# Two-layer hybrid transformer step: attention, gated convolution and routed experts

A Trainium2 kernel in raw Bass, and a series of changes to it. Each change is traced through the code, then its result is given.

The kernel runs 512 sample tokens and 128 prompt tokens through two layers: the first mixes tokens by attention, the second by a gated convolution, and each then adds the output of experts chosen by product keys. SP streams weight chunks into the four buffers of RW; ScalarE copies each, except the modulation chunks, into SH, GpSimd writes the remainder into SL, and TensorE sums three products per chunk. In `experts`, 128 blocks of experts are computed densely for 480 sample tokens, while GpSimd gathers single expert rows into ROWS for the other 160 tokens and VectorE consumes them as picks. Many SBUF names share bytes: SC, ROWS, GB[0] and GL lie in BIG, and AW[1] lies in SK. Counted semaphores order the five engines, so each reuse of a buffer or PSUM bank by another engine rests on a wait.

## The inputs

The reference program's inputs, by name, type and shape:

~~~text
x_prompt: float32 [1, 128, 1024]
x_sample: float32 [1, 512, 1024]
cache_k: float32 [1, 1, 128, 4, 64]
cache_v: float32 [1, 1, 128, 4, 64]
c: float32 [1, 1024]
c_ctx: float32 [1024]
w_ada: float32 [2, 1024, 6144]
b_ada: float32 [2, 6144]
norm_mix: float32 [2, 1024]
norm_ffn: float32 [2, 1024]
norm_final: float32 [1024]
w_qkv: float32 [1, 1024, 1536]
q_gain: float32 [1, 64]
k_gain: float32 [1, 64]
w_o: float32 [1, 1024, 1024]
w_bcx: float32 [1, 1024, 3072]
conv_w: float32 [1, 3, 1024]
conv_b: float32 [1, 1024]
w_conv_out: float32 [1, 1024, 1024]
w_pq: float32 [2, 1024, 2048]
sub_keys: float32 [2, 8, 2, 128, 128]
u_exp: float32 [2, 16384, 1024]
v_exp: float32 [2, 16384, 1024]
~~~

## The kernel

This version passes the check below. Parts that the changes do not touch are left out, as marked.

~~~python
import math
import numpy as np
import concourse.bass as bass
from concourse import mybir
P = 128
ALU = mybir.AluOpType
ACT = mybir.ActivationFunctionType
F32 = mybir.dt.float32
F32R = mybir.dt.float32r
U32 = mybir.dt.uint32
AX_X = mybir.AxisListType.X
D = 1024
DJ = D // P
NS = 512
NP = 128
NT = NS + NP
TT = NT // P
DEPTH = 2
HEADS, KVH, HD = 16, 4, 64
GRID_W = 64
PH, NKEY, TOPK = 8, 128, 16
HC = PH * 2
PICKS = PH * TOPK
EPS = 1e-6
LOWEST = -3.0e38
RAW = 4
NB_E = NKEY
TG = 16
GROUP = 8
NG = 32
ND = NS - NG
GQ = P // NG
PG = PICKS // GQ
NPICK = PICKS + PG
NQ = ND // 4
NTG = ND // TG
N_ADA, N_QKV, N_WO, N_PQ, N_BCX, N_CO = 48, 12, 8, 16, 24, 8
N_FIRST = 2 * DJ
STREAM = [("ada", N_FIRST), ("qkv", N_QKV), ("wo", N_WO), ("pq", N_PQ), ("dense0", 2 * NB_E),
          ("bcx", N_BCX), ("co", N_CO), ("pq1", N_PQ), ("dense1", 2 * NB_E)]
RAW_AT, SPLIT_AT, PROJ_AT = {}, {}, {}
_raw = _split = _proj = 0
for _name, _n in STREAM:
    RAW_AT[_name], SPLIT_AT[_name], PROJ_AT[_name] = _raw, _split, _proj
    _raw += _n
    _split += 0 if _name.startswith("ada") else _n
    _proj += 0 if _name.startswith(("ada", "dense")) else _n
RING = 4
PAIRS = DEPTH * N_ADA // 2
PAIR_0 = N_FIRST // 2
QKV_PAIR = {k: (PAIR_0 + k - 2,) for k in range(2, N_QKV)}
WO_PAIR = {k: (PAIR_0 + 10 + 2 * k, PAIR_0 + 11 + 2 * k) for k in range(7)}
BCX_PAIR = {k: (PAIR_0 + 24 + k - 2,) for k in range(2, 18)}
PAIR_BANK = (7, 6)
SLOT_TILE = (0, TT - 1, 1, 2, 3)
ROUTE_STEPS = 26
ROUTE_SPAN = ((0, 1), (11, 28), (28, 45), (45, 68), (68, 91))
EXP_AT = {9: 0, 25: 1, 42: 2, 65: 3, 88: 4}
PICKS_AT = {12: 0, 46: 1, 69: 2, 92: 3}
def _spread(a, b, k):
    return [a + (b - a) * i // k for i in range(k)]
def tile_of(g):
    return (NG + 4 * g) // P
def token_of(g):
    return (NG + 4 * g) % P
QUAD_BLOCK = _spread(13, 45, (P - NG) // 4) + _spread(47, 70, 32) + _spread(70, 93, 32) + _spread(93, 119, 32)
QUADS_AT = [[g for g in range(NQ) if QUAD_BLOCK[g] == n] for n in range(NB_E)]
PICK_AT = (_spread(20, 28, 9) + _spread(28, 45, 21) + _spread(45, 68, 36) + _spread(68, 91, 36)
           + _spread(91, 127, NPICK - 102))
VPICK_AT = _spread(2, NB_E, NPICK)
C_MEAN, C_HEAD, C_SWAP, C_ID, C_IOTA, C_SEL, C_COS, C_SIN = 0, 128, 256, 384, 512, 640, 672, 1184
C_ALL = 1696
def hybrid_step(nc, xT, cond, consts, wstream, wpairs, bada, gains, hgain, convp, kcache, vcache, subk,
                u_exp, v_exp, u_blocks, v_blocks, g_dram, ge_dram, x_dram, yT, k_new, v_new):
    off = [16512]
    def sb(name, shape, dt, at=None):
        size = int(np.prod(shape[1:])) * 4
        if at is None:
            at = off[0]
            off[0] += size
        return nc.alloc_sbuf_tensor_at(name, shape, dt, offset=at), at
# ... lines 82 to 84 left out
    HL, _ = sb("HL", [P, DJ, NT], F32R)
    BIG, at_BIG = sb("BIG", [P, HC, NT], F32)
    RW, _ = sb("RW", [P, RAW, DJ, P], F32)
    SH, _ = sb("SH", [P, 2, DJ, P], F32R)
    SL, _ = sb("SL", [P, 2, DJ, P], F32R)
    SK, at_SK = sb("SK", [P, HC, NKEY], F32)
    CO, _ = sb("CO", [P, C_ALL], F32)
# ... lines 92 to 94 left out
    ACC, _ = sb("ACC", [P, D], F32)
    small, _ = sb("small", [P, 768], F32)
    at_small = [off[0] - 3072]
    def tiny(name, n, dt=F32, shape=None):
        t, _ = sb(name, shape or [P, n], dt, at=at_small[0])
        at_small[0] += 32 * -(-n // 8)
        return t
    CS = tiny("CS", 16, shape=[P, DJ, 2])
    M = tiny("M", 192, shape=[P, DEPTH, N_ADA, 2])
    GS = tiny("GS", 64, shape=[P, DEPTH, 2, DJ, 2])
    BA = tiny("BA", 96, shape=[P, DEPTH, N_ADA])
    GN = tiny("GN", 40, shape=[P, 5, DJ])
    HG = tiny("HG", 10)
    CV = tiny("CV", 32, shape=[P, DJ, 4])
    EP = tiny("EP", 1)
    MX = tiny("MX", 2)
    NB = tiny("NB", 2)
    RS = tiny("RS", 2)
    RI = tiny("RI", 2)
    Z = tiny("Z", 8)
    TW = tiny("TW", 1)
# ... lines 116 to 118 left out
    TS, _ = sb("TS", [P, PH, TOPK], F32)
    PO, _ = sb("PO", [P, PH, TOPK], U32)
    AB, _ = sb("AB", [P, 2, PICKS], U32)
    ABF, _ = sb("ABF", [P, 2, PICKS], F32)
    I12, _ = sb("I12", [P, 2, PICKS], F32)
    EI, _ = sb("EI", [P, NPICK], U32)
    G, _ = sb("G", [P, PH, TOPK], F32)
    AA, _ = sb("AA", [P, NPICK], F32)
    WW, _ = sb("WW", [P, NPICK], F32)
    MR, _ = sb("MR", [P, 2, 2 * P], F32)
    CS4, _ = sb("CS4", [P, DJ, 32], F32)
    AW = [sb(f"AW{k}", [P, 2, DJ, P], F32, at=at)[0] for k, at in enumerate((at_HTOK, at_SK))]
    QB, _ = sb("QB", [P, 2, NT], F32, at=at_CAND)
    SC, _ = sb("SC", [P, TT, HC, NKEY], F32, at=at_BIG)
    ROWS, _ = sb("ROWS", [P, RING, D], F32, at=at_BIG)
    GT, _ = sb("GT", [P, 2, NKEY, TG], F32, at=at_X)
    OH, _ = sb("OH", [P, 2, 2, 4, P], F32, at=at_H)
    PK, _ = sb("PK", [P, 2, 3, P], F32, at=at_H + 8192)
    GE, _ = sb("GE", [P, 4, NS], F32, at=at_H + 8192 + 3072)
    EQ, _ = sb("EQ", [P, PICKS, TOPK], F32, at=at_WK)
    GB = [sb(f"GB{k}", [P, NTG, GROUP, TG], F32, at=at)[0] for k, at in enumerate((at_BIG + 16384, at_HH))]
    GL, _ = sb("GL", [P, 4, NS], F32, at=at_BIG + 32768)
    WH, _ = sb("WH", [P, 4, NS], F32R, at=at_CAND)
    WL, _ = sb("WL", [P, 4, NS], F32R, at=at_WK)
    SQ, _ = sb("SQ", [P, 2, NT], F32, at=at_H)
    RN, _ = sb("RN", [P, 2, NT], F32, at=at_H + 2 * NT * 4)
    TR, _ = sb("TR", [P, 2, NS], F32, at=at_H + 4 * NT * 4)
    PR = [sb(f"PR{k}", [P, 2, NT], F32, at=at_H + at * NT * 4)[0] for k, at in enumerate((1, 5))]
    PT, _ = sb("PT", [P, 2, NT], F32, at=at_H + 3 * NT * 4)
    KC, _ = sb("KC", [P, 2, P], F32, at=at_CAND)
    VC, _ = sb("VC", [P, 2 * P], F32, at=at_CAND + 1024)
    SQR, _ = sb("SQR", [P, 3, NT], F32, at=at_WK)
    HH2, _ = sb("HH2", [P, DJ, NT], F32R, at=at_BIG + DJ * NT * 4)
    HL2, _ = sb("HL2", [P, DJ, NT], F32R, at=at_H)
    GC, _ = sb("GC", [P, NT], F32, at=at_WK)
    UU, _ = sb("UU", [P, NT], F32, at=at_WK + 2560)
    CC, _ = sb("CC", [P, NT], F32, at=at_CAND)
    RR, _ = sb("RR", [P, NT], F32, at=at_CAND + 2560)
    PS = nc.alloc_psum_tensor("PS", [P, 8, 512], F32)
    PSf = PS[:].rearrange("p b n -> p (b n)")
    def ps_pair(par):
        return PSf[:, par * 1024:par * 1024 + NT]
    def at_var(n):
        return 2048 if n % 2 else 0
    def ps_halves(par):
        return PS[:, 2 * par:2 * par + 2, 0:NT // 2]
    def halves(ap):
        return ap.rearrange("p (b n) -> p b n", b=2)
    PIECES = ((NS, NT, 0), (0, NT // 2, 1), (NT // 2, NS, 1))
    MEAN, HEADM, SWAP, ID = (CO[:, c:c + P] for c in (C_MEAN, C_HEAD, C_SWAP, C_ID))
    IOTA = CO[:, C_IOTA:C_IOTA + NKEY]
    HTOK_PS = PSf[:, 1024:2048]
    IOTA_PS = PSf[:, 2048:2048 + NKEY]
    J16 = IOTA_PS[:, 0:TOPK]
    IF = PSf[:, 2176:2176 + HC * TOPK].rearrange("p (i k) -> p i k", k=TOPK)
    SEL = CO[:, C_SEL:C_SEL + 2]
    FOLD = CO[:, C_SEL:C_SEL + NG]
    COS, SIN = CO[:, C_COS:C_COS + NS], CO[:, C_SIN:C_SIN + NS]
    sem = nc.alloc_semaphore
# ... lines 178 to 182 left out
    proj_done = sem("proj_done")
    evac_done = sem("evac_done")
    eps_done, cs_done, mod_done = sem("eps_done"), sem("cs_done"), sem("mod_done")
    row_copied, row_turned = sem("row_copied"), sem("row_turned")
    axes_in = sem("axes_in")
    aw_in, aw_used = [sem(f"aw_in{k}") for k in range(2)], sem("aw_used")
    sq_done, var_done, rt_done, xn_done = sem("sq_done"), sem("var_done"), sem("rt_done"), sem("xn_done")
    h_done, hl_done = sem("h_done"), sem("hl_done")
    hsq_done, hvar_done, hrt_done, hq_done, hrot_done, hrope_done = (
        sem(n) for n in ("hsq_done", "hvar_done", "hrt_done", "hq_done", "hrot_done", "hrope_done"))
    score_done, nb_done, exp_done, p_done, pt_done, ptc_done, pv_done, o_done = (
        sem(n) for n in ("score_done", "nb_done", "exp_done", "p_done", "pt_done",
                         "ptc_done", "pv_done", "o_done"))
# ... lines 196 to 227 left out
    NORMS = [("mod", 0), ("peer", 0), ("mod", 1), ("peer", 1), ("final", 0)]
    UNITS = [(c, qt) for c in range(DJ) for qt in range(TT)]
    def key_tiles(n):
        return 5 if UNITS[n][1] < 4 else 1
    TURNED = [sum(3 if key_tiles(b) > 1 else 2 for b in range(n + 1)) for n in range(len(UNITS))]
    NORM_STEPS = [0]
    for _n in range(5):
        NORM_STEPS.append(NORM_STEPS[-1] + DJ + int(_n in (2, 4)))
    def squares_of(n, j):
        return SQR[:, j % 3] if n else H[:, j]
    block_cm = nc.Block()
    block = block_cm.__enter__()
    @block.sync
    def _(sp):
        sp.dma_start(CS[:], cond).then_inc(small_in, 16)
        sp.dma_start(BA[:], bada).then_inc(small_in, 16)
        sp.dma_start(GN[:], gains).then_inc(small_in, 16)
        sp.dma_start(HG[:], hgain).then_inc(small_in, 16)
        sp.dma_start(CV[:], convp).then_inc(small_in, 16)
        def chunk(c):
            if c >= RAW:
                sp.wait_ge(raw_used, c + 1 - RAW)
            at = c if c < RAW_AT["dense0"] else c - 2 * NB_E
            sp.dma_start(RW[:, c % RAW], wstream[at]).then_inc(raw_in[c % RAW], 16)
        def pair(i):
            n = i - PAIR_0
            if n > 1:
                sp.wait_ge(aw_used, n - 1)
            sp.dma_start(AW[n % 2][:], wpairs[n]).then_inc(aw_in[n % 2], 16)
        def keys(l):
            sp.wait_ge(aw_used, (WO_PAIR[6][1], BCX_PAIR[17][0])[l] + 1 - PAIR_0)
            sp.dma_start(SK[:], subk[l]).then_inc(sk_in, 16)
# ... lines 260 to 265 left out
        def save_x(l):
            sp.wait_ge(xn_done, (2 * l + 2) * DJ)
            sp.dma_start(x_dram, X[:]).then_inc(x_saved, 16)
        def experts(l):
            r0 = RAW_AT[f"dense{l}"]
            def expert_chunk(r):
                if r < 2 * NB_E:
                    src = u_blocks[l][r] if r < NB_E else v_blocks[l][r - NB_E]
                    sp.wait_ge(raw_used, r0 + r + 1 - RAW)
                    sp.dma_start(RW[:, r % RAW], src).then_inc(raw_in[r % RAW], 16)
            def store_gelu(n):
                sp.wait_ge(gelu_done, 2 + l * NB_E + n + 1)
                sp.dma_start(ge_dram[n], GE[:, n % 4, NG:NS]).then_inc(ge_out[n % 4], 16)
            def store_gates(tg):
                sp.wait_ge(gt_done, 2 + l * NQ + (tg + 1) * (TG // 4))
                sp.dma_start(g_dram[tg], GT[:, tg % 2]).then_inc(gw_done[tg % 2], 16)
            def load_gates(gb):
                if gb == 0:
                    for k in range(2):
                        sp.wait_ge(gw_done[k], 16 * (NTG // 2) * (l + 1))
                elif gb == 1:
                    sp.wait_ge(a_prod, (l + 1) * NB_E)
                else:
                    sp.wait_ge(w_done, l * NB_E + GROUP * (gb - 1))
                sp.dma_start(GB[gb % 2][:], g_dram[:, :, gb * GROUP:(gb + 1) * GROUP].rearrange("g p i t -> p g i t")
                             ).then_inc(gb_in[gb % 2], 16)
            def load_gelu(n):
                if n < NB_E:
                    sp.wait_ge(ge_out[n % 4], 16 * (l * (NB_E // 4) + n // 4 + 1))
                    if n >= 4:
                        sp.wait_ge(wl_done, l * NB_E + n - 3)
                    sp.dma_start(GL[:, n % 4, NG:NS], ge_dram[n]).then_inc(gl_in[n % 4], 16)
            for r in range(3):
                expert_chunk(r)
            for n in range(NB_E):
                expert_chunk(n + 3)
                if n >= 2:
                    store_gelu(n - 2)
                for tg in range(NTG):
                    if QUAD_BLOCK[tg * (TG // 4) + TG // 4 - 1] == n - 2:
                        store_gates(tg)
                if n == QUAD_BLOCK[-1] + 3:
                    load_gates(0)
                    for b in range(4):
                        load_gelu(b)
            for n in range(NB_E):
                if n < 2:
                    store_gelu(NB_E - 2 + n)
                expert_chunk(NB_E + n + 3)
                load_gelu(n + 4)
                if n == 1:
                    load_gates(1)
                if n % GROUP == GROUP - 1 and n + 9 < NB_E:
                    load_gates((n + 9) // GROUP)
                if n == NB_E - 16:
                    sp.dma_start(X[:], x_dram).then_inc(x_back, 16)
        for k in range(N_QKV):
            chunk(RAW_AT["qkv"] + k)
            if k == 3:
                sp.dma_start(CO[:, C_COS:], consts[:, C_COS:]).then_inc(axes_in, 16)
                pair(QKV_PAIR[2][0])
                pair(QKV_PAIR[3][0])
# ... lines 328 to 335 left out
                chunk(RAW_AT["wo"] + RAW + k - 1)
        keys(0)
        for c in range(RAW_AT["wo"] + RAW + 6, RAW_AT["dense0"]):
            chunk(c)
        save_x(0)
        experts(0)
        sp.wait_ge(yt_done, 1)
        for k in range(N_BCX):
            chunk(RAW_AT["bcx"] + k)
            if k == 3:
                pair(BCX_PAIR[2][0])
                pair(BCX_PAIR[3][0])
            elif k > 3 and k in BCX_PAIR:
                pair(BCX_PAIR[k][0])
        keys(1)
        for c in range(RAW_AT["co"], RAW_AT["dense1"]):
            chunk(c)
# ... lines 353 to 355 left out
    def _(pool):
        def split_low(name, n):
            s0 = SPLIT_AT[name]
            with pool.Fori(0, n // RAW) as i:
                for k in range(RAW):
                    pool.wait_ge(hi_done, i * RAW + (s0 + k + 1))
                    nc.gpsimd.tensor_tensor(SL[:, k % 2], RW[:, k], SH[:, k % 2].bitcast(F32),
                                            ALU.subtract).then_inc(raw_used, 1)
        def experts(l):
            s0 = SPLIT_AT[f"dense{l}"]
            def low(r):
                if r < 2 * NB_E:
                    pool.wait_ge(hi_done, s0 + r + 1)
                    nc.gpsimd.tensor_tensor(SL[:, r % 2], RW[:, r % RAW], SH[:, r % 2].bitcast(F32),
                                            ALU.subtract).then_inc(raw_used, 1)
            def gather(table, first, s):
                n, c = (l * 2 + first) * NPICK + s, (s + PICKS) % NPICK
                pool.wait_ge(row_used, n + 1)
                pool.sem_inc(rows_asked)
                nc.gpsimd.indirect_dma_start(
                    ROWS[:, n % RING], None, table[l],
                    bass.IndirectOffsetOnAxis(ap=EI[:, c:c + 1], axis=0)).then_inc(row_in[n % RING], 16)
            low(0)
            for n in range(NB_E):
                low(n + 1)
                for s in range(NPICK):
                    if PICK_AT[s] == n + 1:
                        if s == 0:
                            pool.wait_ge(few_in, 16 * 2 * GQ * (l + 1))
                            pool.wait_ge(rows_free, l + 1)
                        if s == PG:
                            pool.wait_ge(ei_done, l + 1)
                        gather(u_exp, 0, s)
            for n in range(NB_E):
                low(NB_E + n + 1)
                for s in range(NPICK):
                    if VPICK_AT[s] == n + 1:
                        gather(v_exp, 1, s)
        for name, n in (("qkv", N_QKV), ("wo", N_WO), ("pq", N_PQ)):
            split_low(name, n)
        experts(0)
        for name, n in (("bcx", N_BCX), ("co", N_CO), ("pq1", N_PQ)):
            split_low(name, n)
        experts(1)
    @block.tensor
    def _(pe):
        mm = nc.tensor.matmul
        def modulation(name, first=0, end=N_ADA):
            g0, n0 = RAW_AT[name] // RAW, 0
            def rows(i, h):
                for k in (2 * h, 2 * h + 1):
                    pe.wait_ge(raw_in[k], i * 16 + 16 * (g0 + 1))
                pe.wait_ge(row_copied, i * 2 + (n0 + h + 1))
                for j in range(DJ):
                    g = j % 4
                    last = mm(PSf[32 * g:32 * g + 32, 2560 + h * 1024:2816 + h * 1024].rearrange(
                        "p (k n) -> p k n", k=2), CS4[:, j], RW[:, 2 * h:2 * h + 2, j], start=(j < 4), stop=(j >= 4))
                last.then_inc(raw_used, 2)
            def turn(i, h):
                pe.wait_ge(row_copied, i * 2 + (n0 + h + 3))
                for k in range(2):
                    last = mm(PSf[:, bass.ds(i * (2 * RAW) + (6 * 512 + 4 * h + 2 * k), 2)],
                              MR[:, h, k * P:(k + 1) * P], SEL, start=True, stop=True)
                last.then_inc(row_turned, 1)
            i0, i1 = first // RAW, end // RAW
            rows(i0, 0)
            rows(i0, 1)
            turn(i0, 0)
            with pe.Fori(i0 + 1, i1) as i:
                rows(i, 0)
                turn(i - 1, 1)
                rows(i, 1)
                turn(i, 0)
            turn(i1 - 1, 1)
        def pair_rows(i, place=0):
            n, at = i - PAIR_0, PAIR_BANK[place] * 512
            pe.wait_ge(aw_in[n % 2], 16 * (n // 2 + 1))
            pe.wait_ge(row_copied, 2 + i - 1)
            for j in range(DJ):
                g = j % 4
                last = mm(PSf[32 * g:32 * g + 32, at:at + 256].rearrange("p (k n) -> p k n", k=2),
                          CS4[:, j], AW[n % 2][:, :, j], start=(j < 4), stop=(j >= 4))
            last.then_inc(aw_used, 1)
        def pair_turn(i, first):
            pe.wait_ge(row_copied, 2 + i + 1)
            for k in range(2):
                at = 3840 + 4 * (i - first) + 2 * k
                last = mm(PSf[:, at:at + 2], MR[:, i % 2, k * P:(k + 1) * P], SEL, start=True, stop=True)
            last.then_inc(row_turned, 1)
        def pairs_at(table, k):
            first = min(p for t in table.values() for p in t)
            for i in table.get(k - 1, ()):
                pair_turn(i, first)
            for place, i in enumerate(table.get(k, ())):
                pair_rows(i, place)
        def variance(n, j):
            pe.wait_ge(sq_done, NORM_STEPS[n] + j + 1)
            at, sq = at_var(n), squares_of(n, j)
            last = mm(PSf[:, at:at + NS], MEAN, sq[:, 0:NS], start=(j == 0), stop=(j == DJ - 1))
            if n not in (2, 4):
                last = mm(PSf[:, at + NS:at + NT], MEAN, sq[:, NS:NT], start=(j == 0), stop=(j == DJ - 1))
            last.then_inc(var_done, 1)
        def variance_prompt(n):
            pe.wait_ge(sq_done, NORM_STEPS[n + 1])
            for j in range(DJ):
                last = mm(PSf[:, NS:NT], MEAN, H[:, j, NS:NT], start=(j == 0), stop=(j == DJ - 1))
            last.then_inc(var_done, 1)
        def chunk_product(k, hi=HH, lo=HL):
            for j in range(DJ):
                for n, (w, a) in enumerate(((SH, hi), (SH, lo), (SL, hi))):
                    st, sp_ = (j == 0 and n == 0), (j == DJ - 1 and n == 2)
                    for b in range(2):
                        last = mm(PS[:, 2 * (k % 2) + b, 0:NT // 2], w[:, k % 2, j],
                                  a[:, j, b * (NT // 2):(b + 1) * (NT // 2)], start=st, stop=sp_)
            return last
        def first_products(name, ready, base, hi=HH, lo=HL):
            for k in range(2):
                wait_chunk(PROJ_AT[name], RAW_AT[name], k)
            for j in range(DJ):
                pe.wait_ge(ready, base + j + 1)
                for k in range(2):
                    for n, (w, a) in enumerate(((SH, hi), (SH, lo), (SL, hi))):
                        st, sp_ = (j == 0 and n == 0), (j == DJ - 1 and n == 2)
                        for b in range(2):
                            last = mm(PS[:, 2 * k + b, 0:NT // 2], w[:, k, j],
                                      a[:, j, b * (NT // 2):(b + 1) * (NT // 2)], start=st, stop=sp_)
                    if j == DJ - 1:
                        last.then_inc(proj_done, 1)
        def wait_chunk(s, raw, k):
            pe.wait_ge(raw_used, raw + k + 1)
            pe.wait_ge(evac_done, s + k + 1)
        def project(name, first, n, hi=HH, lo=HL, norm=None, pairs={}):
            for k in range(first, n):
                if pairs:
                    pairs_at(pairs, k)
                wait_chunk(PROJ_AT[name], RAW_AT[name], k)
                chunk_product(k, hi, lo).then_inc(proj_done, 1)
                if norm is not None and k >= 2:
                    variance(norm, k - 2)
            if norm is not None:
                variance(norm, DJ - 2)
                variance(norm, DJ - 1)
        pe.sem_inc(proj_done, 2)
        pe.sem_inc(gq_done, 2)
        pe.sem_inc(row_turned, 2)
        pe.wait_ge(const_in, 16)
        pe.wait_ge(cs_done, 1)
        modulation("ada", 0, 8)
        for j in range(DJ):
            variance(0, j)
        modulation("ada", 8, N_FIRST)
        first_products("qkv", hl_done, 0)
        def head_mean(c):
            pe.wait_ge(hsq_done, c + 1)
            if c > 0:
                pe.wait_ge(hrt_done, c)
            for b in range(2):
                last = mm(PS[:, 4 + b, 0:NT // 2], HEADM, SQ[:, c % 2, b * (NT // 2):(b + 1) * (NT // 2)],
                          start=True, stop=True)
            last.then_inc(hvar_done, 1)
        def swap_axes(c):
            pe.wait_ge(hq_done, c + 1)
            if c > 0:
                pe.wait_ge(hrope_done, c)
            mm(PS[:, 6], SWAP, BIG[:, c, 0:NS], start=True, stop=True).then_inc(hrot_done, 1)
        def turn_values(m):
            pe.wait_ge(evac_done, 2 + 10 + m + 1)
# ... lines 523 to 610 left out
        def experts(l, name):
# ... lines 612 to 646 left out
            def v_products(i):
                for k in range(4):
                    pe.wait_ge(raw_used, i * 4 + (r0 + NB_E + k + 1))
                    pe.wait_ge(wl_done, i * 4 + (l * NB_E + k + 1))
                    for dj in range(DJ):
                        for m, (w, a) in enumerate(((SH, WH), (SH, WL), (SL, WH))):
                            start = isinstance(i, int) and i == 0 and k == 0 and m == 0
                            stop = isinstance(i, int) and i > 0 and k == 3 and m == 2
                            last = mm(PS[:, dj, NG:NS], w[:, k % 2, dj], a[:, k, NG:NS], start=start, stop=stop)
                    last.then_inc(v_prod, 1)
            for n in range(NB_E):
                if n in PICKS_AT:
# ... lines 659 to 677 left out
            for j in range(DJ):
                last = nc.tensor.transpose(PSf[:, 1024 + j * P:1024 + (j + 1) * P], ACC[:, j * P:(j + 1) * P], ID)
            last.then_inc(yt_done, 1)
            for j in range(DJ):
                variance(2 * l + 2, j)
            variance_prompt(2 * l + 2)
        experts(0, "pq")
        first_products("bcx", hl_done, 2 * DJ)
        project("bcx", 2, N_BCX, pairs=BCX_PAIR)
        first_products("co", conv_lo, 0, HH2, HL2)
        project("co", 2, N_CO, HH2, HL2, norm=3)
        experts(1, "pq1")
    @block.scalar
    def _(act):
        def split_high(name, g, k, s):
            act.wait_ge(raw_in[k], g * 16 + 16)
            act.wait_ge(proj_done, s + 1)
            nc.scalar.copy(SH[:, k % 2], RW[:, k]).then_inc(hi_done, 1)
        def split_chunk(name, k):
            split_high(name, RAW_AT[name] // RAW + k // RAW, k % RAW, PROJ_AT[name] + k)
        def pairs_out(table, k):
            for place, i in enumerate(table.get(k, ())):
                at = PAIR_BANK[place] * 512
                act.wait_ge(aw_used, i - PAIR_0 + 1)
                act.wait_ge(row_turned, 2 + i - 1)
                nc.scalar.copy(MR[:, i % 2], PSf[:, at:at + 256]).then_inc(row_copied, 1)
        def square(n, j):
            if n > 0 and j > 2:
                act.wait_ge(var_done, NORM_STEPS[n] + j - 2)
            if n == 0:
                act.wait_ge(x_in, 16)
            elif n in (1, 3):
                act.wait_ge(evac_done, 2 + PROJ_AT["wo" if n == 1 else "co"] + j + 1)
            else:
                act.wait_ge(v_acc, (n // 2 - 1) * DJ + j + 1)
            w = NS if n in (2, 4) else NT
            nc.scalar.square(squares_of(n, j)[:, 0:w], X[:, j, 0:w]).then_inc(sq_done, 1)
        def square_prompt(n):
            act.wait_ge(peer_done, n // 2)
            nc.scalar.square(H[:, :, NS:NT], X[:, :, NS:NT]).then_inc(sq_done, 1)
        def load_root():
            nc.scalar.activation(TW[:], EP[:], ACT.Sqrt)
        def root(n):
            act.wait_ge(var_done, NORM_STEPS[n + 1])
            nc.scalar.activation(RR[:], PSf[:, at_var(n):at_var(n) + NT], ACT.Sqrt, bias=EP[:]).then_inc(rt_done, 1)
        def residual(name, norm, following):
            for k in range(2 if name == "co" else 0, DJ):
                split_chunk(name, k)
                if k >= 1 and name == "wo":
                    pairs_out(WO_PAIR, k - 1)
                if k >= 2:
                    square(norm, k - 2)
            load_root()
            split_chunk(following, 0)
            square(norm, DJ - 2)
            split_chunk(following, 1)
            square(norm, DJ - 1)
            root(norm)
        def norm(n):
            if n < 4:
                act.wait_ge(mod_done, n + 1)
            for j in range(DJ):
                act.wait_ge(xn_done, n * DJ + j + 1)
                if n == 4:
                    nc.scalar.activation(H[:, j], H[:, j], ACT.Copy, scale=GN[:, 4, j:j + 1]).then_inc(y_done, 1)
                    continue
                f = n % 2
                for s, (a, b) in enumerate(((NS, NT), (0, NS))):
                    nc.scalar.activation(H[:, j, a:b], H[:, j, a:b], ACT.Identity,
                                         scale=GS[:, n // 2, f, j, s:s + 1],
                                         bias=M[:, n // 2, 3 * f * DJ + j, s:s + 1])
                act.drain()
                nc.scalar.copy(HH[:, j], H[:, j]).then_inc(h_done, 1)
        def copy_rows(name, first=0, end=N_ADA):
            n0 = 0
            with act.Fori(first // RAW, end // RAW) as i:
# ... lines 754 to 772 left out
        def head_squares(c):
            act.wait_ge(evac_done, 2 + c + 1)
            if c > 1:
                act.wait_ge(hvar_done, c - 1)
            nc.scalar.square(SQ[:, c % 2], BIG[:, c]).then_inc(hsq_done, 1)
        def head_roots(c):
            act.wait_ge(hvar_done, c + 1)
            if c > 1:
                act.wait_ge(hq_done, c - 1)
            nc.scalar.activation(halves(RN[:, c % 2]), ps_halves(2), ACT.Sqrt, bias=EP[:]).then_inc(hrt_done, 1)
        for k in range(2, N_QKV):
            split_chunk("qkv", k)
# ... lines 785 to 791 left out
        act.wait_ge(vt_done, 2)
        act.dma_start(v_new, BIG[:, 10:12, NS:NT]).then_inc(out_done, 16)
        act.wait_ge(hrope_done, 10)
        act.dma_start(k_new, BIG[:, 8:10, NS:NT]).then_inc(out_done, 16)
        def out_high(n):
            c, qt = UNITS[n]
            act.wait_ge(pv_done, n + 1)
            nc.scalar.copy(HH[:, c, qt * P:(qt + 1) * P], PSf[:, 3584:3584 + P]).then_inc(o_done, 1)
        def turned(n):
            w = key_tiles(n) * P
            for half in range(2):
                act.wait_ge(pt_done, 2 * n + half + 1)
                nc.scalar.copy(PT[:, half, 0:min(w, NS)],
                               PSf[:, 2048 + half * 512:2048 + half * 512 + min(w, NS)]).then_inc(ptc_done, 1)
            if w > NS:
                nc.scalar.copy(PT[:, :, NS:NT], PSf[:, 3072:3072 + 2 * P].rearrange("p (h k) -> p h k", h=2)
# ... lines 808 to 824 left out
        def experts(l, name):
# ... lines 826 to 829 left out
            def scores_out(k):
                act.wait_ge(sc_ps, l * HC + k + 1)
                at = 2048 + (k % 2) * 1024
                nc.scalar.copy(SC[:, :, k], PSf[:, at:at + NT].rearrange("p (s n) -> p s n", n=NKEY)).then_inc(sc_done, 1)
# ... lines 834 to 870 left out
            def softmax(slot):
                act.wait_ge(sm_in, l * TT + slot + 1)
                nc.scalar.activation(G[:], G[:], ACT.Exp).then_inc(sm_out, 1)
            def picks_out(t):
                act.wait_ge(pick_ps, l * 4 + t + 1)
                nc.scalar.copy(PK[:, t % 2].rearrange("p q t -> p (q t)"), PSf[:, 2560:2560 + 3 * P]).then_inc(pick_done, 1)
            def w_high(n):
                if n < NB_E:
                    act.wait_ge(w_done, l * NB_E + n + 1)
                    if n >= 4:
                        act.wait_ge(v_prod, l * NB_E + n - 3)
                    nc.scalar.copy(WH[:, n % 4, NG:NS], GL[:, n % 4, NG:NS]).then_inc(wh_done, 1)
            def few_tokens():
                act.wait_ge(pick_ready, l * 4 + 1)
                g_picks = G[:].rearrange("p h k -> p (h k)")
                for g in range(GQ):
                    to, at = slice(g * NG, (g + 1) * NG), slice(g * PG, (g + 1) * PG)
                    act.dma_start(EI[to, PICKS:NPICK], EI[0:NG, at]).then_inc(few_in, 16)
                    act.dma_start(WW[to, PICKS:NPICK], g_picks[0:NG, at]).then_inc(few_in, 16)
            high(0)
            act.wait_ge(few_ps, l + 1)
            nc.scalar.copy(HTOK[:], PSf[:, 3072:4096]).then_inc(few_done, 1)
            for n in range(NB_E):
                high(n + 1)
# ... lines 895 to 909 left out
            for n in range(NB_E):
                if n < NB_E - 1:
                    high(NB_E + n + 1)
                w_high(n + 2)
                if n == 0:
                    act.wait_ge(a_done, l + 1)
                    nc.scalar.activation(AA[:], AA[:], ACT.Gelu_apprx_tanh).then_inc(g_done, 1)
        experts(0, "pq")
        act.wait_ge(v_prod, NB_E)
        split_chunk("bcx", 0)
        split_chunk("bcx", 1)
        for j in range(DJ):
            square(2, j)
        load_root()
        square_prompt(2)
        root(2)
        norm(2)
        def conv_high(j):
            act.wait_ge(evac_done, 2 + PROJ_AT["bcx"] + 3 * j + 3)
            nc.scalar.copy(HH2[:, j], BIG[:, j]).then_inc(conv_hi, 1)
        for q in range(2, N_BCX):
            split_chunk("bcx", q)
            pairs_out(BCX_PAIR, q - 1)
            if q % 3 == 1 and q > 1:
                conv_high(q // 3 - 1)
        split_chunk("co", 0)
        split_chunk("co", 1)
        conv_high(DJ - 1)
        residual("co", 3, "pq1")
        experts(1, "pq1")
        for j in range(DJ):
            square(4, j)
        load_root()
        square_prompt(4)
        root(4)
        norm(4)
        act.wait_ge(y_done, DJ)
        act.dma_start(yT, H[:]).then_inc(out_done, 16)
        act.wait_ge(out_done, 48)
    @block.vector
    def _(dve):
        v = nc.vector
        def modulation(pair, *parts):
            dve.wait_ge(row_turned, 2 + pair + 1)
            for l, c0, c1, at in parts:
                v.tensor_tensor(M[:, l, c0:c1], PSf[:, at:at + 2 * (c1 - c0)].rearrange("p (c s) -> p c s", s=2),
                                BA[:, l, c0:c1].unsqueeze(2).to_broadcast([P, c1 - c0, 2]), ALU.add)
            dve.drain()
        def gains_of(l, f):
            return v.scalar_tensor_tensor(GS[:, l, f], M[:, l, (3 * f + 1) * DJ:(3 * f + 2) * DJ], 1.0,
                                          GN[:, 2 * l + f].unsqueeze(2).to_broadcast([P, DJ, 2]), ALU.add, ALU.mult)
        def norm(n):
            dve.wait_ge(rt_done, n + 1)
            v.reciprocal(RR[:], RR[:])
            dve.drain()
            def scaled(j):
                v.tensor_tensor(H[:, j], X[:, j], RR[:], ALU.mult).then_inc(xn_done, 1)
            def low(j):
                dve.wait_ge(h_done, n * DJ + j + 1)
                v.tensor_tensor(HL[:, j], H[:, j], HH[:, j].bitcast(F32), ALU.subtract).then_inc(hl_done, 1)
            first = DJ if n in (0, 4) else 2
            for j in range(first):
                scaled(j)
            if n == 4:
                return
            if n == 0:
                modulation(PAIR_0 - 1, (0, 0, N_FIRST, 3072))
                gains_of(0, 0).then_inc(mod_done, 1)
            for j in range(DJ):
                if j + first < DJ:
                    scaled(j + first)
                low(j)
        def queries_out(l, name):
            for k in range(N_PQ):
                dve.wait_ge(proj_done, PROJ_AT[name] + k + 3)
                if k > 1:
                    dve.wait_ge(sc_ps, l * HC + k - 1)
                v.tensor_copy(halves(QB[:, k % 2]), ps_halves(k % 2)).then_inc(evac_done, 1)
        def gate_scalar(i, k, l, s):
            return M[:, l].rearrange("p c s -> p (c s)")[:, bass.ds(i * (2 * RAW) + (2 * 2 * DJ + 2 * k + s), 1)]
# ... lines 990 to 1021 left out
        def route_halves(n):
            slot = n % TT
            dve.wait_ge(sc_done, 2 + (n // TT + 1) * HC)
            yield from top16(V16, I16, lambda i: SC[:, slot, i], lambda i: SC[:, slot, i], HC, 4)
            v.tensor_copy(IF, I16[:])
            vv = V16[:].rearrange("p (h c) k -> p h c k", c=2)
            v.tensor_tensor(CAND[:], vv[:, :, 0].unsqueeze(3).to_broadcast([P, PH, TOPK, TOPK]),
                            vv[:, :, 1].unsqueeze(2).to_broadcast([P, PH, TOPK, TOPK]), ALU.add)
            dve.drain()
            yield
        def route(n, picks_before):
# ... lines 1033 to 1041 left out
            v.tensor_scalar(AB[:, 1], po, 15, None, ALU.bitwise_and)
            v.tensor_tensor(G[:], TS[:], TS[:, :, 0:1].to_broadcast([P, PH, TOPK]), ALU.subtract).then_inc(sm_in, 1)
            dve.drain()
            v.tensor_copy(ABF[:], AB[:])
# ... lines 1046 to 1070 left out
        def experts(l):
            def one_hots(g):
# ... lines 1073 to 1076 left out
                v.tensor_tensor(OH[:, par], IOTA_PS.unsqueeze(1).unsqueeze(1).to_broadcast(shape),
                                pk[:, 0:2, t:t + 4].unsqueeze(3).to_broadcast(shape), ALU.is_equal).then_inc(oh_eq, 1)
            def wait_row(n):
                dve.wait_ge(row_in[n % RING], 16 * (n // RING + 1))
            def u_pick(s):
                n, c = l * 2 * NPICK + s, (s + PICKS) % NPICK
                wait_row(n)
                if s == 0:
                    dve.wait_ge(few_done, l + 1)
                v.tensor_tensor_reduce(ROWS[:, n % RING], ROWS[:, n % RING], HTOK[:] if s < PG else HTOK_PS,
                                       1.0, 0.0, ALU.mult, ALU.add, AA[:, c:c + 1]).then_inc(row_used, 1)
            def v_pick(s):
                n, c, acc = (l * 2 + 1) * NPICK + s, (s + PICKS) % NPICK, HTOK if s < PG else ACC
                wait_row(n)
                v.scalar_tensor_tensor(acc[:], ROWS[:, n % RING], AA[:, c:c + 1], acc[:],
                                       ALU.mult, ALU.add).then_inc(row_used, 1)
            def route_slot(slot):
                yield from route_halves(l * TT + slot)
                if slot == 1:
                    dve.sem_inc(rows_free, 1)
                yield from route(l * TT + slot, l * 4 + min(slot, max(slot - 1, 1)))
                dve.drain()
                if slot == 1:
                    v.tensor_copy(WW[:, 0:PICKS], G[:].rearrange("p h k -> p (h k)"))
                    dve.drain()
                else:
                    dve.drain().then_inc(pick_ready, 1)
# ... lines 1104 to 1119 left out
            def weight(n):
# ... lines 1121 to 1123 left out
                w = GL[:, n % 4, NG:NS].rearrange("p (g t) -> p g t", t=TG)
                v.tensor_tensor(w, w, GB[gb % 2][:, :, n % GROUP], ALU.mult).then_inc(w_done, 1)
            def weight_low(n):
                dve.wait_ge(wh_done, l * NB_E + n + 1)
                if n >= 4:
                    dve.wait_ge(v_prod, l * NB_E + n - 3)
                v.tensor_tensor(WL[:, n % 4, NG:NS], GL[:, n % 4, NG:NS], WH[:, n % 4, NG:NS].bitcast(F32),
                                ALU.subtract).then_inc(wl_done, 1)
# ... lines 1132 to 1154 left out
            for dj in range(DJ):
                x = X[:, dj, 0:NS]
                v.scalar_tensor_tensor(x, PS[:, dj], M[:, l, 5 * DJ + dj, 1:2], x, ALU.mult, ALU.add).then_inc(v_acc, 1)
            dve.wait_ge(yt_done, l + 1)
            for j in range(DJ):
# ... lines 1160 to 1207 left out
        for n in range(len(UNITS)):
# ... lines 1209 to 1214 left out
            for half in range(2):
# ... lines 1216 to 1219 left out
                v.tensor_scalar(pr, pr, RI[:, half:half + 1], None,
                                ALU.mult).then_inc(p_done, 1)
            if n > 1:
                out_low(n - 2)
# ... lines 1224 to 1230 left out
        norm(1)
        dve.wait_ge(out_done, 32)
        queries_out(0, "pq")
        experts(0)
        norm(2)
        def conv_low(j):
            dve.wait_ge(conv_hi, j + 1)
            v.tensor_tensor(HL2[:, j], BIG[:, j], HH2[:, j].bitcast(F32), ALU.subtract).then_inc(conv_lo, 1)
        for q in range(N_BCX):
# ... lines 1240 to 1242 left out
            if part == 0:
                v.tensor_copy(halves(GC[:]), ps).then_inc(evac_done, 1)
                dve.drain()
            elif part == 1:
                v.tensor_tensor(halves(UU[:]), halves(GC[:]), ps, ALU.mult).then_inc(evac_done, 1)
                dve.drain()
                v.tensor_scalar(CC[:], UU[:], CV[:, j, 1:2], CV[:, j, 3:4], ALU.mult, ALU.add)
# ... lines 1250 to 1258 left out
            else:
                v.tensor_tensor(halves(BIG[:, j]), halves(CC[:]), ps, ALU.mult).then_inc(evac_done, 1)
                dve.drain()
        conv_low(DJ - 1)
# ... lines 1263 to 1270 left out
def _constants():
# ... lines 1272 to 1274 left out
    c[:, C_HEAD:C_HEAD + P] = (p[:, None] // HD == p[None, :] // HD) / np.float32(HD)
    c[:, C_SWAP:C_SWAP + P] = p[:, None] == (p[None, :] ^ 16)
    c[:, C_ID:C_ID + P] = np.eye(P)
    c[:, C_IOTA:C_IOTA + NKEY] = np.arange(NKEY)
    for s in range(32):
        c[:, C_SEL + s] = p % 32 == s
    axis = HD // 2
    inv = (np.float32(10000.0) ** (-np.arange(0, axis, 2, dtype=np.float32) / np.float32(axis))).astype(np.float32)
    t = np.arange(NS)
    place = np.where((p % HD < axis)[:, None], (t // GRID_W)[None, :], (t % GRID_W)[None, :]).astype(np.float32)
    ang = (place * inv[p % 16][:, None]).astype(np.float32)
    c[:, C_COS:C_COS + NS] = np.cos(ang)
    c[:, C_SIN:C_SIN + NS] = np.sin(ang) * np.where(p % 32 < 16, -1.0, 1.0)[:, None]
    return c
def kernel(x_prompt, x_sample, cache_k, cache_v, c, c_ctx, w_ada, b_ada, norm_mix, norm_ffn, norm_final,
# ... lines 1290 to 1292 left out
    def cols(w):
        return np.ascontiguousarray(w.reshape(DJ, P, -1, P).transpose(2, 1, 0, 3))
# ... lines 1295 to 1328 left out
    ap = {n: nc.dram_tensor(n, v.shape, F32, kind="ExternalInput").ap() for n, v in ins.items()}
    op = {n: nc.dram_tensor(n, s, F32, kind="ExternalOutput").ap() for n, s in outs.items()}
    hybrid_step(nc, ap["xT"], ap["cond"], ap["consts"], ap["wstream"], ap["wpairs"], ap["bada"], ap["gains"], ap["hgain"],
                ap["convp"], ap["kcache"], ap["vcache"], ap["subk"], [ap["u_exp0"], ap["u_exp1"]],
                [ap["v_exp0"], ap["v_exp1"]], ap["u_blk"], ap["v_blk"],
                nc.dram_tensor("router_weights", (NTG, P, NB_E, TG), F32, kind="Internal").ap(),
                nc.dram_tensor("gate_acts", (NB_E, P, ND), F32, kind="Internal").ap(),
                nc.dram_tensor("x_spill", (P, DJ, NT), F32, kind="Internal").ap(), op["yT"], op["k_new"], op["v_new"])
# ... lines 1337 to 1343 left out
~~~

## The check

Each version is built for the chip and then run in the instruction-level simulator with its race detector on. The run must end, and the outputs must be finite and agree with the reference within bounds. A version can fail by a data race (a PSUM bank conflict among them), a semaphore race, a deadlock, NaN or inf, wrong values, a read of memory that it has not written, or a refusal by the build. The simulator fills memory that was never written with NaN and refuses most reads of bytes that still belong to an earlier tile.

## Change 1, to the kernel above

~~~diff
--- before.py
+++ after.py
@@ -45,7 +45,7 @@
     _raw += _n
     _split += 0 if _name.startswith("ada") else _n
     _proj += 0 if _name.startswith(("ada", "dense")) else _n
-RING = 4
+RING = 6
 PAIRS = DEPTH * N_ADA // 2
 PAIR_0 = N_FIRST // 2
 QKV_PAIR = {k: (PAIR_0 + k - 2,) for k in range(2, N_QKV)}
~~~

The change raises RING from 4 to 6, which lengthens ROWS, still placed at at_BIG, by two rows of D values. Two things are to be checked: whether rows 4 and 5 of ROWS cover no part of SC that route_halves has yet to read, and whether those rows are out of use whenever GB[0], at at_BIG + 16384, holds loaded gates.

One slot of SC is HC × NKEY floats, 8192 bytes per partition, and one row of ROWS is 4096. Both tensors start at `at_BIG`, so rows 0 to 3 cover slots 0 and 1, and rows 4 and 5 cover bytes 16384 to 24575, which are slot 2. All five slots are filled before any routing, by the `sc_done` wait in `route_halves`. VectorE posts `rows_free` under `if slot == 1:`, before slot 2 is read; ROUTE_SPAN gives slot 2 blocks 28 to 45.

PICK_AT puts picks 4 and 5 at blocks 23 and 24, so GpSimd asks for their rows in turns 22 and 23. Its waits for these gathers are `few_in`, `rows_free` and `row_used`, and none counts slot 2. Gathered rows replace the scores, and slot 2's read of SC meets bytes that now belong to ROWS. A chip would lose those scores too.

GB[0] spans bytes 16384 to 31743 and is first loaded at turn 118 + 3 = 121, while u_exp gathers go on to turn 125 and v_exp gathers run through the next 128 blocks. That is a second fault, met long after block 28.

Verdict: it reads memory that it has not written, or goes out of bounds.

Result: the version read memory that it had not written, or went out of bounds.

~~~text
RuntimeError: Attempt to read data for sbuf tensor SC_94 (id: 51) accessed memory that's potentially conflicting with
  - ROWS_95 (line 81, 
~~~

## Change 2, to the kernel above

This one passes the check and is taken as given; later changes start from it.

~~~diff
--- before.py
+++ after.py
@@ -45,7 +45,7 @@
     _raw += _n
     _split += 0 if _name.startswith("ada") else _n
     _proj += 0 if _name.startswith(("ada", "dense")) else _n
-RING = 4
+RING = 6
 PAIRS = DEPTH * N_ADA // 2
 PAIR_0 = N_FIRST // 2
 QKV_PAIR = {k: (PAIR_0 + k - 2,) for k in range(2, N_QKV)}
@@ -130,7 +130,8 @@
     AW = [sb(f"AW{k}", [P, 2, DJ, P], F32, at=at)[0] for k, at in enumerate((at_HTOK, at_SK))]
     QB, _ = sb("QB", [P, 2, NT], F32, at=at_CAND)
     SC, _ = sb("SC", [P, TT, HC, NKEY], F32, at=at_BIG)
-    ROWS, _ = sb("ROWS", [P, RING, D], F32, at=at_BIG)
+    ROWS = [sb(f"ROWS{k}", [P, D], F32, at=at_BIG + k * D * 4 if k < 4 else at_SK + (k - 4) * D * 4)[0]
+            for k in range(RING)]
     GT, _ = sb("GT", [P, 2, NKEY, TG], F32, at=at_X)
     OH, _ = sb("OH", [P, 2, 2, 4, P], F32, at=at_H)
     PK, _ = sb("PK", [P, 2, 3, P], F32, at=at_H + 8192)
@@ -339,10 +340,10 @@
             chunk(c)
         save_x(0)
         experts(0)
-        sp.wait_ge(yt_done, 1)
         for k in range(N_BCX):
             chunk(RAW_AT["bcx"] + k)
             if k == 3:
+                sp.wait_ge(yt_done, 1)
                 pair(BCX_PAIR[2][0])
                 pair(BCX_PAIR[3][0])
             elif k > 3 and k in BCX_PAIR:
@@ -373,13 +374,13 @@
                 pool.wait_ge(row_used, n + 1)
                 pool.sem_inc(rows_asked)
                 nc.gpsimd.indirect_dma_start(
-                    ROWS[:, n % RING], None, table[l],
+                    ROWS[n % RING][:], None, table[l],
                     bass.IndirectOffsetOnAxis(ap=EI[:, c:c + 1], axis=0)).then_inc(row_in[n % RING], 16)
             low(0)
             for n in range(NB_E):
                 low(n + 1)
                 for s in range(NPICK):
-                    if PICK_AT[s] == n + 1:
+                    if PICK_AT[s] == n + 2:
                         if s == 0:
                             pool.wait_ge(few_in, 16 * 2 * GQ * (l + 1))
                             pool.wait_ge(rows_free, l + 1)
@@ -389,7 +390,7 @@
             for n in range(NB_E):
                 low(NB_E + n + 1)
                 for s in range(NPICK):
-                    if VPICK_AT[s] == n + 1:
+                    if max(VPICK_AT[s], 3) == n + 3:
                         gather(v_exp, 1, s)
         for name, n in (("qkv", N_QKV), ("wo", N_WO), ("pq", N_PQ)):
             split_low(name, n)
@@ -738,9 +739,6 @@
                 act.wait_ge(mod_done, n + 1)
             for j in range(DJ):
                 act.wait_ge(xn_done, n * DJ + j + 1)
-                if n == 4:
-                    nc.scalar.activation(H[:, j], H[:, j], ACT.Copy, scale=GN[:, 4, j:j + 1]).then_inc(y_done, 1)
-                    continue
                 f = n % 2
                 for s, (a, b) in enumerate(((NS, NT), (0, NS))):
                     nc.scalar.activation(H[:, j, a:b], H[:, j, a:b], ACT.Identity,
@@ -915,14 +913,13 @@
                     act.wait_ge(a_done, l + 1)
                     nc.scalar.activation(AA[:], AA[:], ACT.Gelu_apprx_tanh).then_inc(g_done, 1)
         experts(0, "pq")
-        act.wait_ge(v_prod, NB_E)
+        load_root()
+        for j in range(DJ):
+            square(2, j)
+        square_prompt(2)
+        root(2)
         split_chunk("bcx", 0)
         split_chunk("bcx", 1)
-        for j in range(DJ):
-            square(2, j)
-        load_root()
-        square_prompt(2)
-        root(2)
         norm(2)
         def conv_high(j):
             act.wait_ge(evac_done, 2 + PROJ_AT["bcx"] + 3 * j + 3)
@@ -937,15 +934,15 @@
         conv_high(DJ - 1)
         residual("co", 3, "pq1")
         experts(1, "pq1")
+        load_root()
         for j in range(DJ):
             square(4, j)
-        load_root()
         square_prompt(4)
         root(4)
-        norm(4)
-        act.wait_ge(y_done, DJ)
-        act.dma_start(yT, H[:]).then_inc(out_done, 16)
-        act.wait_ge(out_done, 48)
+        for j in range(DJ):
+            act.wait_ge(y_done, j + 1)
+            act.dma_start(yT[:, j], H[:, j]).then_inc(out_done, 16)
+        act.wait_ge(out_done, 32 + 16 * DJ)
     @block.vector
     def _(dve):
         v = nc.vector
@@ -967,11 +964,13 @@
             def low(j):
                 dve.wait_ge(h_done, n * DJ + j + 1)
                 v.tensor_tensor(HL[:, j], H[:, j], HH[:, j].bitcast(F32), ALU.subtract).then_inc(hl_done, 1)
-            first = DJ if n in (0, 4) else 2
+            if n == 4:
+                for j in range(DJ):
+                    v.scalar_tensor_tensor(H[:, j], X[:, j], GN[:, 4, j:j + 1], RR[:], ALU.mult, ALU.mult).then_inc(y_done, 1)
+                return
+            first = DJ if n == 0 else 2
             for j in range(first):
                 scaled(j)
-            if n == 4:
-                return
             if n == 0:
                 modulation(PAIR_0 - 1, (0, 0, N_FIRST, 3072))
                 gains_of(0, 0).then_inc(mod_done, 1)
@@ -1083,12 +1082,12 @@
                 wait_row(n)
                 if s == 0:
                     dve.wait_ge(few_done, l + 1)
-                v.tensor_tensor_reduce(ROWS[:, n % RING], ROWS[:, n % RING], HTOK[:] if s < PG else HTOK_PS,
+                v.tensor_tensor_reduce(ROWS[n % RING][:], ROWS[n % RING][:], HTOK[:] if s < PG else HTOK_PS,
                                        1.0, 0.0, ALU.mult, ALU.add, AA[:, c:c + 1]).then_inc(row_used, 1)
             def v_pick(s):
                 n, c, acc = (l * 2 + 1) * NPICK + s, (s + PICKS) % NPICK, HTOK if s < PG else ACC
                 wait_row(n)
-                v.scalar_tensor_tensor(acc[:], ROWS[:, n % RING], AA[:, c:c + 1], acc[:],
+                v.scalar_tensor_tensor(acc[:], ROWS[n % RING][:], AA[:, c:c + 1], acc[:],
                                        ALU.mult, ALU.add).then_inc(row_used, 1)
             def route_slot(slot):
                 yield from route_halves(l * TT + slot)
~~~

## Change 3, on top of change 2

~~~diff
--- before.py
+++ after.py
@@ -68,8 +68,9 @@
 PICK_AT = (_spread(20, 28, 9) + _spread(28, 45, 21) + _spread(45, 68, 36) + _spread(68, 91, 36)
            + _spread(91, 127, NPICK - 102))
 VPICK_AT = _spread(2, NB_E, NPICK)
-C_MEAN, C_HEAD, C_SWAP, C_ID, C_IOTA, C_SEL, C_COS, C_SIN = 0, 128, 256, 384, 512, 640, 672, 1184
-C_ALL = 1696
+SPREAD = D / 32.0
+C_MEAN, C_HEAD, C_SWAP, C_ID, C_IOTA, C_SEL, C_GRP, C_COS, C_SIN = 0, 128, 256, 384, 512, 640, 672, 680, 1192
+C_ALL = 1704
 def hybrid_step(nc, xT, cond, consts, wstream, wpairs, bada, gains, hgain, convp, kcache, vcache, subk,
                 u_exp, v_exp, u_blocks, v_blocks, g_dram, ge_dram, x_dram, yT, k_new, v_new):
     off = [16512]
@@ -154,7 +155,8 @@
     GC, _ = sb("GC", [P, NT], F32, at=at_WK)
     UU, _ = sb("UU", [P, NT], F32, at=at_WK + 2560)
     CC, _ = sb("CC", [P, NT], F32, at=at_CAND)
-    RR, _ = sb("RR", [P, NT], F32, at=at_CAND + 2560)
+    SV, _ = sb("SV", [P, NT // 4], F32, at=at_CAND + 2560)
+    DG, _ = sb("DG", [P, 4, NT // 4], F32, at=at_CAND + 3200)
     PS = nc.alloc_psum_tensor("PS", [P, 8, 512], F32)
     PSf = PS[:].rearrange("p b n -> p (b n)")
     def ps_pair(par):
@@ -169,6 +171,8 @@
     MEAN, HEADM, SWAP, ID = (CO[:, c:c + P] for c in (C_MEAN, C_HEAD, C_SWAP, C_ID))
     IOTA = CO[:, C_IOTA:C_IOTA + NKEY]
     HTOK_PS = PSf[:, 1024:2048]
+    def rr_ps(n):
+        return ps_halves(2 if n else 1)
     IOTA_PS = PSf[:, 2048:2048 + NKEY]
     J16 = IOTA_PS[:, 0:TOPK]
     IF = PSf[:, 2176:2176 + HC * TOPK].rearrange("p (i k) -> p i k", k=TOPK)
@@ -187,6 +191,7 @@
     row_copied, row_turned = sem("row_copied"), sem("row_turned")
     axes_in = sem("axes_in")
     aw_in, aw_used = [sem(f"aw_in{k}") for k in range(2)], sem("aw_used")
+    ri_done, rr_done = sem("ri_done"), sem("rr_done")
     sq_done, var_done, rt_done, xn_done = sem("sq_done"), sem("var_done"), sem("rt_done"), sem("xn_done")
     h_done, hl_done = sem("h_done"), sem("hl_done")
     hsq_done, hvar_done, hrt_done, hq_done, hrot_done, hrope_done = (
@@ -451,16 +456,23 @@
                 pair_rows(i, place)
         def variance(n, j):
             pe.wait_ge(sq_done, NORM_STEPS[n] + j + 1)
-            at, sq = at_var(n), squares_of(n, j)
-            last = mm(PSf[:, at:at + NS], MEAN, sq[:, 0:NS], start=(j == 0), stop=(j == DJ - 1))
-            if n not in (2, 4):
-                last = mm(PSf[:, at + NS:at + NT], MEAN, sq[:, NS:NT], start=(j == 0), stop=(j == DJ - 1))
+            at, sq, w = at_var(n), squares_of(n, j), NT // 4
+            for g in range(4):
+                end = min((g + 1) * w, NS if n in (2, 4) else NT)
+                last = mm(PSf[32 * g:32 * g + 32, at:at + end - g * w], MEAN[:, 0:32], sq[:, g * w:end],
+                          start=(j == 0), stop=(j == DJ - 1))
             last.then_inc(var_done, 1)
         def variance_prompt(n):
             pe.wait_ge(sq_done, NORM_STEPS[n + 1])
+            w = NT // 4
             for j in range(DJ):
-                last = mm(PSf[:, NS:NT], MEAN, H[:, j, NS:NT], start=(j == 0), stop=(j == DJ - 1))
+                last = mm(PSf[96:128, w - NP:w], MEAN[:, 0:32], H[:, j, NS:NT], start=(j == 0), stop=(j == DJ - 1))
             last.then_inc(var_done, 1)
+        def spread_roots(n):
+            pe.wait_ge(ri_done, n + 1)
+            for b in range(2):
+                last = mm(rr_ps(n)[:, b], MEAN, DG[:, 2 * b:2 * b + 2].rearrange("p g t -> p (g t)"), start=True, stop=True)
+            last.then_inc(rr_done, 1)
         def chunk_product(k, hi=HH, lo=HL):
             for j in range(DJ):
                 for n, (w, a) in enumerate(((SH, hi), (SH, lo), (SL, hi))):
@@ -496,6 +508,7 @@
             if norm is not None:
                 variance(norm, DJ - 2)
                 variance(norm, DJ - 1)
+                spread_roots(norm)
         pe.sem_inc(proj_done, 2)
         pe.sem_inc(gq_done, 2)
         pe.sem_inc(row_turned, 2)
@@ -504,6 +517,7 @@
         modulation("ada", 0, 8)
         for j in range(DJ):
             variance(0, j)
+        spread_roots(0)
         modulation("ada", 8, N_FIRST)
         first_products("qkv", hl_done, 0)
         def head_mean(c):
@@ -682,6 +696,7 @@
             for j in range(DJ):
                 variance(2 * l + 2, j)
             variance_prompt(2 * l + 2)
+            spread_roots(2 * l + 2)
         experts(0, "pq")
         first_products("bcx", hl_done, 2 * DJ)
         project("bcx", 2, N_BCX, pairs=BCX_PAIR)
@@ -720,7 +735,7 @@
             nc.scalar.activation(TW[:], EP[:], ACT.Sqrt)
         def root(n):
             act.wait_ge(var_done, NORM_STEPS[n + 1])
-            nc.scalar.activation(RR[:], PSf[:, at_var(n):at_var(n) + NT], ACT.Sqrt, bias=EP[:]).then_inc(rt_done, 1)
+            nc.scalar.activation(SV[:], PSf[:, at_var(n):at_var(n) + NT // 4], ACT.Sqrt, bias=EP[:]).then_inc(rt_done, 1)
         def residual(name, norm, following):
             for k in range(2 if name == "co" else 0, DJ):
                 split_chunk(name, k)
@@ -957,16 +972,22 @@
                                           GN[:, 2 * l + f].unsqueeze(2).to_broadcast([P, DJ, 2]), ALU.add, ALU.mult)
         def norm(n):
             dve.wait_ge(rt_done, n + 1)
-            v.reciprocal(RR[:], RR[:])
+            v.reciprocal(SV[:], SV[:])
             dve.drain()
+            v.tensor_tensor(DG[:], CO[:, C_GRP:C_GRP + 4].unsqueeze(2).to_broadcast([P, 4, NT // 4]),
+                            SV[:].unsqueeze(1).to_broadcast([P, 4, NT // 4]), ALU.mult).then_inc(ri_done, 1)
+            dve.wait_ge(rr_done, n + 1)
             def scaled(j):
-                v.tensor_tensor(H[:, j], X[:, j], RR[:], ALU.mult).then_inc(xn_done, 1)
+                v.scalar_tensor_tensor(halves(H[:, j]), rr_ps(n), SPREAD, halves(X[:, j]), ALU.mult, ALU.mult).then_inc(xn_done, 1)
             def low(j):
                 dve.wait_ge(h_done, n * DJ + j + 1)
                 v.tensor_tensor(HL[:, j], H[:, j], HH[:, j].bitcast(F32), ALU.subtract).then_inc(hl_done, 1)
             if n == 4:
+                v.tensor_scalar(GN[:, 4], GN[:, 4], SPREAD, None, ALU.mult)
+                dve.drain()
                 for j in range(DJ):
-                    v.scalar_tensor_tensor(H[:, j], X[:, j], GN[:, 4, j:j + 1], RR[:], ALU.mult, ALU.mult).then_inc(y_done, 1)
+                    v.scalar_tensor_tensor(halves(H[:, j]), rr_ps(4), GN[:, 4, j:j + 1], halves(X[:, j]),
+                                           ALU.mult, ALU.mult).then_inc(y_done, 1)
                 return
             first = DJ if n == 0 else 2
             for j in range(first):
@@ -1277,6 +1298,8 @@
     c[:, C_IOTA:C_IOTA + NKEY] = np.arange(NKEY)
     for s in range(32):
         c[:, C_SEL + s] = p % 32 == s
+    for g in range(4):
+        c[:, C_GRP + g] = p // 32 == g
     axis = HD // 2
     inv = (np.float32(10000.0) ** (-np.arange(0, axis, 2, dtype=np.float32) / np.float32(axis))).astype(np.float32)
     t = np.arange(NS)
~~~

The change computes variances in four 32-partition groups, takes roots in SV, and spreads them through DG and a MEAN matmul into PSUM, where norm reads rr_ps. Two things are to be checked: whether the banks of rr_ps(n) stay free of other writes until norm(n)'s last read, and whether the groups filled by variance and variance_prompt reach the same tokens, correctly scaled, through DG.

`rr_ps(0)` is banks 2 and 3. After `spread_roots(0)`, modulation writes banks 5, 6 and 7; `first_products("qkv", hl_done, 0)` writes banks 2 and 3 only after `low(0)`, behind all eight `scaled(j)` and a drain. The other norms use banks 4 and 5. For n = 1 and 3 the variance is in bank 4 too, but `ri_done` follows `root`'s read of it. The scores that next write bank 4 need queries summed over all eight j, which VectorE copies out after the norm. After n = 2, bcx products use banks 0 to 3 and pairs bank 7. Nothing follows n = 4.

Group g holds tokens 160g to 160g + 159 in partitions 32g to 32g + 31. For n = 2 and 4, group 3 has tokens 480 to 511 in columns 0 to 31, and `variance_prompt` fills columns 32 to 159. Its start flag clears written-bits, not data, by the Trainium skill's PSUM page.

DG keeps one group per column block, so MEAN sums 32 equal values over D, and SPREAD = D / 32 restores the root. Half b takes groups 2b and 2b + 1, the 320 tokens of `halves`. For n = 4 the factor enters through GN once.

Verdict: it passes the check.

Result: the version passed the check.

## Change 4, on top of change 2

~~~diff
--- before.py
+++ after.py
@@ -340,10 +340,10 @@
             chunk(c)
         save_x(0)
         experts(0)
+        sp.wait_ge(yt_done, 1)
         for k in range(N_BCX):
             chunk(RAW_AT["bcx"] + k)
             if k == 3:
-                sp.wait_ge(yt_done, 1)
                 pair(BCX_PAIR[2][0])
                 pair(BCX_PAIR[3][0])
             elif k > 3 and k in BCX_PAIR:
~~~

The change moves SP's yt_done wait from the k == 3 step of the bcx loop to just before that loop. Two things are to be checked: whether yt_done can be reached without any bcx chunk queued behind the wait, and whether the first pair loads into AW[0] and AW[1] still follow the last uses of HTOK and SK.

`yt_done` is posted by TensorE after its eight transposes of ACC, inside `experts(0, "pq")`. The readers of bcx chunks all stand later: TensorE's `first_products("bcx", hl_done, 2 * DJ)` follows its `experts(0, "pq")`, GpSimd's `split_low` for bcx follows its `experts(0)`, and ScalarE's `split_chunk("bcx", 0)` follows `root(2)`, whose `var_done` 25 is posted after `yt_done`. VectorE takes bcx products only after `norm(2)`. SP has by then issued all 256 expert chunks, the gates, the gelu stores and loads and the reload of X, which are everything `experts(0)` asks of it. So the count arrives with no bcx chunk loaded.

Pair 24 fills AW[0] over HTOK, and pair 25 fills AW[1] over SK, where ROWS[4] and ROWS[5] also lie. `v_pick` uses those rows to build its sums in HTOK and in ACC, and TensorE's matmuls with FOLD read HTOK before its transposes of ACC. Both loads still follow the `yt_done` wait in SP's program, and the Trainium skill's DMA page says a wait is taken on the issuing sequencer before dispatch. Their own waits, `aw_used` 23 and 24, are unchanged. Chunks 0 to 3 merely load later, into RW behind `raw_used`.

Verdict: it passes the check.

Result: the version passed the check.
